# A change to a kernel

A Trainium2 kernel in raw Bass. Each change is traced through the code before it is run; then its result is given, and at the end why.

## The inputs

From the reference program:

~~~python
D_MODEL = 1024
BATCH = 1
SEQ = 128
DEPTH = 2
DEC_BATCH = 1
DEC_SEQ = 256
PAST_LEN = 128
GRID_W = 64
N_MIXERS = 2
EPS = 1e-6
N_MOD = 9
D_FF = 2816
FFN_RES = 0.5
D_RNN = 1280
RG_BLOCKS = 10
RG_BLOCK = D_RNN // RG_BLOCKS
CONV_W = 4
CONV_PAD_L = (CONV_W - 1) // 2
RG_C = 8.0
GLA_HEADS = 4
GLA_QK = D_MODEL // 2
GLA_V = D_MODEL
GLA_DK = GLA_QK // GLA_HEADS
GLA_DV = GLA_V // GLA_HEADS
GLA_RANK = 16
GLA_TAU = 16.0
GLA_CHUNK = 32
GLA_IN = 2 * GLA_QK + 2 * GLA_V + 2 * GLA_RANK
kernel_name = "hybrid_rglru_gla_diffusion_step"
~~~

The reference program's inputs, by name, type and shape:

~~~text
x_prompt: float32 [1, 128, 1024]
x_sample: float32 [1, 256, 1024]
c: float32 [1, 1024]
state_rglru: float32 [1, 1, 2, 1280]
state_gla: float32 [1, 1, 2, 4, 128, 256]
c_ctx: float32 [1024]
ada_w: float32 [2, 1024, 9216]
ada_b: float32 [2, 9216]
norm_g: float32 [2, 3, 1024]
ffn_w_in: float32 [2, 2, 1024, 5632]
ffn_w_out: float32 [2, 2, 2816, 1024]
rg_w_in: float32 [1, 1024, 2560]
rg_conv_w: float32 [1, 4, 1280]
rg_conv_b: float32 [1, 1280]
rg_w_a: float32 [1, 2, 10, 128, 128]
rg_b_a: float32 [1, 2, 1280]
rg_w_i: float32 [1, 2, 10, 128, 128]
rg_b_i: float32 [1, 2, 1280]
rg_lambda: float32 [1, 2, 1280]
rg_w_out: float32 [1, 1280, 1024]
gla_w_in: float32 [1, 1024, 3104]
gla_w_g2: float32 [1, 2, 16, 512]
gla_b_g: float32 [1, 2, 512]
gla_norm: float32 [1, 1024]
gla_w_out: float32 [1, 1024, 1024]
final_norm: float32 [1024]
~~~

## The kernel

This version passes the check below. Parts that the changes do not touch are left out, as marked.

~~~python
from contextlib import ExitStack
import numpy as np
import concourse.bass as bass
from concourse import mybir
F32 = mybir.dt.float32
F32R = mybir.dt.float32r
U8 = mybir.dt.uint8
ACT = mybir.ActivationFunctionType
ALU = mybir.AluOpType
P = 128
D = 1024
DC = D // P
TP, TS = 128, 256
T = TP + TS
GROUPS = [(0, TP, 0), (TP, TS, 1)]
GRID_W = 64
ROWS = TS // GRID_W
EPS = 1e-6
N_MOD = 9
DF = 2816
FC = DF // P
DR = 1280
RC = DR // P
CW = 4
HEADS = 4
DV = 256
RANK = 16
TAU = 16.0
QSCALE = float(P) ** -0.5
NT = T // P
LEVELS = [64, 32, 16, 8, 4, 2, 1]
NLEV = len(LEVELS)
RG_SEQ = [("x", 0), ("x", 1), ("x", 2), ("x", 3), ("x", 4), ("x", 5), ("g", 0), ("b", 0), ("g", 2), ("x", 6),
          ("b", 1), ("g", 3), ("x", 7), ("b", 2), ("g", 4), ("b", 3), ("x", 8), ("b", 4), ("g", 5), ("x", 9),
          ("g", 6), ("b", 5), ("b", 6), ("b", 7), ("g", 7), ("b", 8), ("b", 9), ("g", 8)]
RG_AT = {item: n for n, item in enumerate(RG_SEQ)}
HALF_AHEAD_OF = {("x", 5): 0, ("b", 9): 8}
GATE_PAIRS = (0, 8)
GATES_BEFORE = [0, 4, 7, 10, 13, 16, 19, 22, 25, 29]
X_BANK = [0, 1, 2, 3, 0, 1, 0, 1, 0, 1]
X_AFTER_CONV = {4: 1, 5: 2, 6: 5, 7: 6, 8: 7, 9: 8}
B_BANK = [2, 3, 2, 3, 2, 3, 0, 2, 3, 1]
B_AFTER_CONV = {0: 3, 1: 4, 6: 9, 9: 10}
B_AFTER_GELU = {2: 1, 3: 2, 4: 3, 5: 4, 7: 5, 8: 6}
def gates_of(m):
    return (m, m + 1) if m in GATE_PAIRS else (m,)
def block_of(m):
    return RG_AT["g", m] if ("g", m) in RG_AT else RG_AT["g", m - 1]
RING = 4
KH = FC // 2
WMAX = KH * P
PHASES = [("ffn_in0", 2 * FC, DC * P), ("ffn_out0", 2 * DC, WMAX), ("rg", len(RG_SEQ), DC * P),
          ("rg_out", DC, RC * P),
          ("ffn_in1", 2 * FC, DC * P), ("ffn_out1", 2 * DC, WMAX),
          ("ffn_in2", 2 * FC, DC * P), ("ffn_out2", 2 * DC, WMAX),
          ("gla_qk", DC, DC * P), ("gla_v", DC, DC * P), ("gla_r", DC, DC * P), ("gla_out", DC, DC * P),
          ("ffn_in3", 2 * FC, DC * P), ("ffn_out3", 2 * DC, WMAX)]
BASE, WIDTH, COUNT = {}, [], {}
for _name, _n, _w in PHASES:
    assert _n % RING == 0
# ... lines 61 to 66 stand in the diff
ADA_TURN = [6, 4, 4]
ADA_LAST = [2, 4, 4]
ADA_IN = [ADA_TURNS * ADA_TURN[f] + ADA_LAST[f] for f in range(3)]
ADA_OUT = 2 * DC
ADA_OUT_AT = [0, 0, 1, 1, 1, 2, 1, 1, 1, 2, 1, 1, 1, 1, 1, 1]
assert sum(ADA_OUT_AT) == ADA_OUT
assert ADA_START + sum(ADA_IN) + 3 * ADA_OUT == 2 * ADA_PER_LAYER
ADA_RING = 2
SMALL = {}
_at = 0
for _name, _w in [("c", 2 * DC), ("ada_b", 2 * ADA_PER_LAYER), ("norm_g", 6 * DC), ("final_g", DC),
                  ("conv_w", RC * CW), ("conv_b", RC), ("gate_b", 4 * RC), ("lam", 2 * RC), ("h0", 2 * RC),
                  ("gla_b", 2 * HEADS), ("gla_g", DC), ("wz", DC * 2 * RANK), ("ident", P)]:
    SMALL[_name] = (_at, _at + _w)
    _at += _w
SMALL_W = _at
def build(nc, d):
    ctx = ExitStack()
    def sb(name, shape, dt=F32, scope=None):
        return (scope or ctx).enter_context(nc.sbuf_tensor(name, shape, dt))
    def sem(name):
        return ctx.enter_context(nc.semaphore(name))
    with ctx:
        x = sb("x", [P, DC, T])
        raw = sb("raw", [P, RING, WMAX])
        w_hi_sb = sb("w_hi_sb", [P, RING, WMAX], F32R)
        w_lo_sb = sb("w_lo_sb", [P, RING, WMAX], F32R)
        ada_raw = sb("ada_raw", [P, ADA_RING, DC * P])
        small = sb("small", [P, SMALL_W])
        sb("gap", [P, 2 * DC])
        mod_all = sb("mod_all", [P, 2 * ADA_PER_LAYER, 2])
        mod = mod_all[:, :, :].rearrange("p (l j) c -> p l j c", l=2)
        mod_turn = sb("mod_turn", [P, max(ADA_TURN), 2])
        gain = sb("gain", [P, 6, DC, 2])
        halfgate = sb("halfgate", [P, 4, DC, 2])
        ones = sb("ones", [P, P])
        eps = sb("eps", [P, 1])
        rgc = sb("rgc", [P, 12, 2 * RC])
        rg_state = sb("rg_state", [P, 2, RC])
        tmp_a = sb("tmp_a", [P, 2, T])
        tmp_b = sb("tmp_b", [P, 2, T])
        spare = sb("spare", [P, 8])
        scr = sb("scr", [P, 4, T])
        ss, sq, sq_last = (scr[:, j, :] for j in range(3))
        diag = scr[:, 3, :].rearrange("p (a b) -> p a b", a=NT)
        rstd = sb("rstd", [P, HEADS * NT])
        hbuf_scope = ExitStack()
        h_hi = sb("h_hi", [P, DC, T], F32R, hbuf_scope)
# ... lines 115 to 167 left out
        at = 4 * DV
        bl = extra[:, at:at + 4 * HEADS].rearrange("p (h j) -> p h j", h=HEADS)
        ebl = extra[:, at + 4 * HEADS:at + 6 * HEADS].rearrange("p (h j) -> p h j", h=HEADS)
        at += 6 * HEADS
        zT = extra[0:2 * RANK, at:at + T]
# ... lines 173 to 212 left out
        w_loaded = [sem(f"w_loaded{s}") for s in range(RING)]
        w_hi = sem("w_hi")
        w_split = sem("w_split")
        w_used = sem("w_used")
        drained = sem("drained")
        ada_loaded = [sem(f"ada_loaded{s}") for s in range(ADA_RING)]
        ada_first_loaded = [sem(f"ada_first_loaded{s}") for s in range(ADA_START // 2)]
        ada_used = sem("ada_used")
        csil_ready = sem("csil_ready")
        ada_half = sem("ada_half")
        turn_taken = sem("turn_taken")
        crow_loaded = sem("crow_loaded")
        crow_ready = sem("crow_ready")
        consts = sem("consts")
        x_ready = sem("x_ready")
        x_sample = sem("x_sample")
        sq_sample = sem("sq_sample")
        y_sample = sem("y_sample")
        h_prompt = sem("h_prompt")
        pool_seq = sem("pool_seq")
        dve_seq = sem("dve_seq")
        act_seq = sem("act_seq")
        sq_made = sem("sq_made")
        sq_added = sem("sq_added")
        sum_done = sem("sum_done")
        std_ready = sem("std_ready")
        sq_ready = sem("sq_ready")
        factor_ready = sem("factor_ready")
        rinv_ready = sem("rinv_ready")
        y_ready = sem("y_ready")
        hhi_ready = sem("hhi_ready")
        h_ready = sem("h_ready")
        silu_ready = sem("silu_ready")
        ahi_ready = sem("ahi_ready")
        a_ready = sem("a_ready")
        tap_ready = sem("tap_ready")
        conv_step = sem("conv_step")
        conv_done = sem("conv_done")
        xchi_ready = sem("xchi_ready")
        xc_ready = sem("xc_ready")
        gate_done = sem("gate_done")
        tanh_a = sem("tanh_a")
        tanh_i = sem("tanh_i")
        gate_read = sem("gate_read")
        rg_root = sem("rg_root")
        rg_p = sem("rg_p")
        rg_q = sem("rg_q")
        rg_u = sem("rg_u")
        rg_first = sem("rg_first")
# ... lines 262 to 267 stand in the diff
        rg_yready = sem("rg_yready")
        rgc_ready = sem("rgc_ready")
        gelu_ready = sem("gelu_ready")
        z_done = sem("z_done")
        z_copied = sem("z_copied")
        zz_done = sem("zz_done")
        sp_ready = sem("sp_ready")
        neg_b_ready = sem("neg_b_ready")
        zz_drained = sem("zz_drained")
        b_ready = sem("b_ready")
        v_copied = sem("v_copied")
        d_ready = sem("d_ready")
        d_by_dve = sem("d_by_dve")
        e_ready = sem("e_ready")
        qkt_ready = sem("qkt_ready")
        s_done = sem("s_done")
        s_drained = sem("s_drained")
        bl_ready = sem("bl_ready")
        ei_ready = sem("ei_ready")
        kbar_ready = sem("kbar_ready")
        qe_ready = sem("qe_ready")
        q_ready = sem("q_ready")
        ofactor = sem("ofactor")
        obc = sem("obc")
        kt_done = sem("kt_done")
        kt_copied = sem("kt_copied")
        u_done = sem("u_done")
        u_copied = sem("u_copied")
        st_ready = sem("st_ready")
        o_done = sem("o_done")
        o_copied = sem("o_copied")
        r_copied = sem("r_copied")
        state_out = sem("state_out")
        r_tanh = sem("r_tanh")
        v_taken = sem("v_taken")
        half_g = sem("half_g")
        osum_done = sem("osum_done")
        ostd = sem("ostd")
        osg = sem("osg")
        og = sem("og")
        oghi = sem("oghi")
        og_ready = sem("og_ready")
        class Seq:
            def __init__(self, eng, s):
                self.eng, self.s, self.n, self.i, self.per = eng, s, 0, None, 0
            def value(self):
                return self.n if self.i is None else self.i * self.per + self.n
            def mark(self, ins):
# ... lines 316 to 323 left out
        STAGE_BEFORE = [None, "ffn_out0", "rg_out", "ffn_out1", "ffn_out2", "gla_out", "ffn_out3"]
# ... lines 325 to 364 left out
        def _(sp):
            def load_block(src, i, b):
                s = b % RING
                sp.dma_start(raw[:, s, 0:src.shape[2]],
                             src[bass.ds(RING * i + b, 1)].rearrange("a p k -> p (a k)")).then_inc(w_loaded[s], 16)
            def phase(name, src):
                base = BASE[name]
                start = 0 if base else 2
                with sp.Fori(start, COUNT[name] // RING) as i:
                    for b in range(RING):
                        sp.wait_ge(w_split, RING * i + (base + b - RING + 1))
                        load_block(src, i, b)
# ... lines 377 to 391 left out
            sp.wait_ge(w_split, 1)
            load_block(d["ffn_in"][0], 0, RING)
            sp.dma_start(extra[:, :], d["c_row"].to_broadcast([P, 2 * D])).then_inc(crow_loaded, 16)
            for b in range(RING + 1, 2 * RING):
                sp.wait_ge(w_split, b - RING + 1)
                load_block(d["ffn_in"][0], 0, b)
            phase("ffn_in0", d["ffn_in"][0])
            phase("ffn_out0", d["ffn_out"][0])
            for n, (kind, m) in enumerate(RG_SEQ):
                s, g = n % RING, len(gates_of(m))
                sp.wait_ge(w_split, BASE["rg"] + n - RING + 1)
                if kind == "g":
                    sp.dma_start(raw[:, s, 0:g * 4 * P].rearrange("p (a k) -> p a k", a=g),
                                 d["rg_gates"][m:m + g].rearrange("a p k -> p a k")).then_inc(w_loaded[s], 16)
                else:
                    sp.dma_start(raw[:, s, 0:DC * P], d["rg_in"][2 * m + (kind == "b")]).then_inc(w_loaded[s], 16)
            phase("rg_out", d["rg_out"])
            for f in (1, 2):
                phase(f"ffn_in{f}", d["ffn_in"][f])
                phase(f"ffn_out{f}", d["ffn_out"][f])
            for name in ("gla_qk", "gla_v", "gla_r", "gla_out"):
                phase(name, d[name])
                if name == "gla_qk":
                    sp.wait_ge(ada_used, 2 * ADA_PER_LAYER)
                    sp.dma_start(ada_raw[:, :, :].rearrange("p a b -> p (a b)"), d["s0"]).then_inc(s0_loaded, 16)
            phase("ffn_in3", d["ffn_in"][3])
            phase("ffn_out3", d["ffn_out"][3])
            for m in range(DC):
                sp.wait_ge(h_ready, 8 * 6 + m + 1)
                sp.dma_start(d["y"][:, m, :], y_out[:, m, :]).then_inc(out_done, 16)
            sp.wait_ge(out_done, 16 * DC)
            sp.wait_ge(state_out, 16 * (HEADS + 1))
        @block.gpsimd
        def _(pool):
            seq = Seq(pool, pool_seq)
            pool.memset(csil[:, :, :], 0.0).then_inc(csil_cleared, 1)
            pool.memset(ones[:, :], 1.0).then_inc(consts, 1)
            pool.memset(eps[:, :], EPS).then_inc(consts, 1)
            pool.memset(reset[:, :], 1.0).then_inc(consts, 1)
            pool.wait_ge(consts, 3)
            pool.memset(reset[:, :].rearrange("p (n t) -> p n t", t=P)[:, :, 0:1], 0.0).then_inc(consts, 1)
            def ada_run(first, n):
                with pool.Fori(0, n // ADA_RING) as i:
                    for b in range(ADA_RING):
                        pool.wait_ge(ada_used, ADA_RING * i + (first + b - ADA_RING + 1))
                        pool.wait_ge(consts, 1)
                        pool.dma_start(ada_raw[:, b, :],
                                       d["ada_w"][bass.ds(ADA_RING * i + (first + b), 1)].rearrange("a p k -> p (a k)")
                                       ).then_inc(ada_loaded[b], 16)
            def ada_load(n):
                pool.wait_ge(ada_used, n - ADA_RING + 1)
                pool.dma_start(ada_raw[:, n % ADA_RING, :], d["ada_w"][n]).then_inc(ada_loaded[n % ADA_RING], 16)
            def low_y(m):
# ... lines 445 to 450 stand in the diff
                n_ada += ADA_IN[f]
                if f == 0:
                    pool.wait_ge(w_used, BASE["ffn_out0"])
                    pool.dma_start(mask_in, d["masks"]).then_inc(masks_loaded, 16)
                for n in range(n_ada, n_ada + ADA_OUT):
# ... lines 456 to 461 stand in the diff
                pool.wait_ge(b_ready, 2 * hd + 2)
                for l, s in enumerate(LEVELS):
                    n = hd * NLEV + l
                    if of_dve(n):
                        continue
                    if n >= 4:
                        pn = n - 4
                        pool.wait_ge(s_done, pn // NLEV * (NLEV + 1) + pn % NLEV + 2)
                    f, b, eq, ek, ref_f, ref_b = halves(hd, s, n)
                    nc.gpsimd.tensor_tensor(eq[:, :, 1, :], f[:, :, 1, :], ref_f, ALU.subtract)
                    nc.gpsimd.tensor_tensor(eq[:, :, 0, :], b[:, :, 0, :], ref_b, ALU.subtract)
                    nc.gpsimd.tensor_tensor(ek[:, :, 0, :], ref_f, f[:, :, 0, :], ALU.subtract)
                    nc.gpsimd.tensor_tensor(ek[:, :, 1, :], ref_b, b[:, :, 1, :], ALU.subtract).then_inc(d_ready, 1)
        @block.tensor
        def _(pe):
            def tile(out, slot, ks, hi, lo, start, stop, at=0):
                for j, k in enumerate(ks):
                    w = slice((at + j) * P, (at + j + 1) * P)
                    pe.matmul(out, w_hi_sb[:, slot, w], hi[k], start=start and j == 0, stop=False)
                    pe.matmul(out, w_hi_sb[:, slot, w], lo[k], start=False, stop=False)
                    last = pe.matmul(out, w_lo_sb[:, slot, w], hi[k], start=False,
                                     stop=stop and j == len(ks) - 1)
                return last
            h_chunks = ([h_hi[:, k, :] for k in range(DC)], [h_lo[:, k, :] for k in range(DC)])
            a_chunks = ([a_hi[:, k, :] for k in range(FC)], [a_lo[:, k, :] for k in range(FC)])
            y_chunks = ([y_hi[:, k, :] for k in range(RC)], [y_lo[:, k, :] for k in range(RC)])
            def keep_busy(n, out=bank[7]):
                for _ in range(n):
                    pe.matmul(out[:, 0:P], ones[:, :], ident, start=True, stop=True)
            def first_sums(q):
                pe.wait_ge(sq_added, (DC - 2) * (q + 1))
                for t in range(NT):
                    pe.matmul(sum_ps[:, t:t + 1], ss[:, t * P:(t + 1) * P], ones[:, 0:1], start=t == 0, stop=False)
            def norm_sums(q):
                if q:
                    first_sums(q)
                    keep_busy(2)
                if q:
                    pe.wait_ge(sq_sample, q)
                for t in (1, 2, 0):
                    if t == 0:
                        pe.wait_ge(sq_ready, q + 1)
                    last = pe.matmul(sum_ps[:, t:t + 1], sq_last[:, t * P:(t + 1) * P], ones[:, 0:1], start=False,
                                     stop=t == 0)
                last.then_inc(sum_done, 1)
            def first_norm_sums():
                pe.wait_ge(sq_added, DC - 2)
                for j in range(2):
# ... lines 510 to 530 left out
            def arriving(base, ks, chunks, hi_ready, ready, n0, early=5, bank=bank, together=RING):
                for b in range(together):
                    pe.wait_ge(w_split, base + b + 1)
                for k in range(early):
# ... lines 535 to 538 left out
                    for b in range(together):
                        pe.matmul(bank[b][:, 0:T], w_hi_sb[:, b, w], chunks[0][k], start=k == 0, stop=False)
                        pe.matmul(bank[b][:, 0:T], w_lo_sb[:, b, w], chunks[0][k], start=False, stop=False)
                    pe.wait_ge(ready, n0 + k + 1)
                    for b in range(together):
                        pe.matmul(bank[b][:, 0:T], w_hi_sb[:, b, w], chunks[1][k], start=False, stop=False)
                pe.wait_ge(ready, n0 + len(ks))
                for b in range(together):
                    tile(bank[b][:, 0:T], b, ks[early:], *chunks, False, True, early).then_inc(w_used, 1)
                for b in range(together, RING):
                    pe.wait_ge(w_split, base + b + 1)
                    tile(bank[b][:, 0:T], b, ks, *chunks, True, True).then_inc(w_used, 1)
            def one_tile_blocks(name, chunks, ks, hi_ready, ready, n0, early=5, together=RING):
                base, n = BASE[name], COUNT[name]
# ... lines 553 to 557 left out
                with pe.Fori(1, n // RING) as i:
                    for b in range(RING):
                        pe.wait_ge(drained, RING * i + (base + b - RING + 1))
                        pe.wait_ge(w_split, RING * i + (base + b + 1))
                        tile(bank[b][:, 0:T], b, ks, *chunks, True, True).then_inc(w_used, 1)
# ... lines 563 to 574 left out
            def first_tiles():
                def part(k, tiles):
                    w = slice(k * P, (k + 1) * P)
                    pe.wait_ge(hhi_ready, k + 1)
                    for b in tiles:
                        if k == 0:
                            pe.wait_ge(w_split, b + 1)
                        pe.matmul(bank[b][:, 0:T], w_hi_sb[:, b, w], h_chunks[0][k], start=k == 0, stop=False)
                        pe.matmul(bank[b][:, 0:T], w_lo_sb[:, b, w], h_chunks[0][k], start=False, stop=False)
                    pe.wait_ge(h_ready, k + 1)
                    for b in tiles:
                        last = pe.matmul(bank[b][:, 0:T], w_hi_sb[:, b, w], h_chunks[1][k], start=False, stop=k == DC - 1)
                        if k == DC - 1:
                            last.then_inc(w_used, 1)
# ... lines 589 to 610 left out
                pe.wait_ge(w_split, RING)
                tile(bank[fourth][:, 0:T], fourth, range(3), *h_chunks, True, False)
                part(DC - 1, three)
                tile(bank[fourth][:, 0:T], fourth, range(3, DC), *h_chunks, False, True, 3).then_inc(w_used, 1)
            def ffn_out(f):
                base, n = BASE[f"ffn_out{f}"], COUNT[f"ffn_out{f}"]
                with pe.Fori(0, n // RING) as i:
                    for b in range(RING):
# ... lines 619 to 623 left out
                        pe.wait_ge(w_split, RING * i + (base + b + 1))
                        tile(bank[t][:, 0:T], b, range(KH * half, KH * half + KH), *a_chunks,
                             half == 0, half == 1).then_inc(w_used, 1)
# ... lines 627 to 634 left out
            base = BASE["rg"]
            pe.wait_ge(drained, base)
            arriving(base, range(DC), h_chunks, hhi_ready, h_ready, DC, DC - 1, bank, RING - 1)
            def gate_tiles(mm):
                n = block_of(mm)
                pe.wait_ge(w_split, BASE["rg"] + n + 1)
                pe.wait_ge(xc_ready, mm + 1)
                at = 4 * (mm - RG_SEQ[n][1])
                for t, out in enumerate((6, 7, 4, 5)):
# ... lines 644 to 647 left out
                    last = tile(bank[out][:, 0:T], n % RING, [0], [xc_hi[:, mm % 3, :]], [xc_lo[:, mm % 3, :]],
                                True, True, at + t)
                    if t == 3 and mm == gates_of(RG_SEQ[n][1])[-1]:
                        last.then_inc(w_used, 1)
                    else:
                        last.then_inc(gate_done, 1)
            for n, (kind, m) in enumerate(RG_SEQ):
                if n < RING:
                    continue
                if (kind, m) in HALF_AHEAD_OF:
                    gate_tiles(HALF_AHEAD_OF[kind, m])
                pe.wait_ge(w_split, base + n + 1)
                if kind == "g":
                    for mm in gates_of(m):
# ... lines 662 to 664 left out
                if kind == "x":
# ... lines 666 to 673 left out
                tile(bank[out][:, 0:T], n % RING, range(DC), *h_chunks, True, True).then_inc(w_used, 1)
            base = BASE["rg_out"]
# ... lines 676 to 679 left out
            for b in range(RING, DC):
                pe.wait_ge(w_split, base + b + 1)
                tile(bank[b - RING][:, 0:T], b % RING, range(RC), *y_chunks, True, True).then_inc(w_used, 1)
# ... lines 683 to 685 left out
            base = BASE["gla_qk"]
# ... lines 687 to 694 left out
            for b in range(RING, DC):
                pe.wait_ge(drained, base + b - RING + 1)
                pe.wait_ge(w_split, base + b + 1)
                tile(bank[b % RING][:, 0:T], b % RING, range(DC), *h_chunks, True, True).then_inc(w_used, 1)
# ... lines 699 to 707 left out
            def value_part(b, t):
                base = BASE["gla_v"]
                if t == 0:
                    pe.wait_ge(w_split, base + b + 1)
# ... lines 712 to 717 left out
                for half in range(2):
                    out = bank[V_BANKS[2 * t + half]][:, :]
                    c = slice(512 * half, 512 * half + 512)
                    pe.matmul(out, h_hi[:, b, tok], w_hi_sb[:, s, c], start=b == 0, stop=False)
                    pe.matmul(out, h_hi[:, b, tok], w_lo_sb[:, s, c], start=False, stop=False)
                    last = pe.matmul(out, h_lo[:, b, tok], w_hi_sb[:, s, c], start=False, stop=b == DC - 1)
                if t == NT - 1:
                    last.then_inc(w_used, 1)
            def r_part(b, half):
                if half == 0:
# ... lines 728 to 731 left out
                    pe.wait_ge(w_split, BASE["gla_r"] + b + 1)
                ks = range(DC // 2 * half, DC // 2 * half + DC // 2)
                last = tile(bank[b % 2][:, 0:T], b % RING, ks, *h_chunks, half == 0, half == 1, ks[0])
                if half:
                    last.then_inc(w_used, 1)
# ... lines 737 to 825 left out
                        chunk_states(STATE_AT.index(s))
                    if levels:
                        level(levels.pop(0))
                    r_part(s - DC, 1)
                for n in levels:
                    level(n)
                if s in SUM_AT:
                    output_sums(SUM_AT.index(s), s - DC + 1)
                if s in OUT_AT:
                    outputs(OUT_AT.index(s))
                if s in TURN_AT:
                    turn_keys(TURN_AT.index(s))
            spread(2)
            output_sums(HEADS - 1, DC)
            base = BASE["gla_out"]
            og_chunks = ([og_hi[:, k, :] for k in range(DC)], [og_lo[:, k, :] for k in range(DC)])
            pe.wait_ge(r_copied, DC - 1)
            pe.wait_ge(st_ready, HEADS)
            pe.wait_ge(u_copied, HEADS)
            for b in range(RING - 1):
                pe.wait_ge(w_split, base + b + 1)
            for k in range(DC):
                if k == 4:
                    spread(HEADS - 1)
                w = slice(k * P, (k + 1) * P)
                pe.wait_ge(oghi, k + 1)
                for b in range(RING - 1):
                    out = bank[GLA_OUT_BANK[b]][:, 0:T]
                    pe.matmul(out, w_hi_sb[:, b, w], og_chunks[0][k], start=k == 0, stop=False)
                    pe.matmul(out, w_lo_sb[:, b, w], og_chunks[0][k], start=False, stop=False)
                pe.wait_ge(og_ready, k + 1)
                for b in range(RING - 1):
                    last = pe.matmul(bank[GLA_OUT_BANK[b]][:, 0:T], w_hi_sb[:, b, w], og_chunks[1][k], start=False,
                                     stop=k == DC - 1)
                    if k == DC - 1:
                        last.then_inc(w_used, 1)
            pe.wait_ge(r_copied, DC)
            for b in range(RING - 1, DC):
                pe.wait_ge(w_split, base + b + 1)
                if b >= RING:
                    pe.wait_ge(drained, base + b - RING + 1)
                tile(bank[GLA_OUT_BANK[b % RING]][:, 0:T], b % RING, range(DC), *og_chunks, True, True).then_inc(w_used, 1)
            ffn(3, 5)
            norm(6)
        @block.scalar
        def _(act):
            A = nc.scalar.activation
            seq = Seq(act, act_seq)
# ... lines 874 to 879 stand in the diff
                w = WIDTH[n]
                A(w_hi_sb[:, s, 0:w], raw[:, s, 0:w], ACT.Copy).then_inc(w_hi, 1)
            def ahead(n):
                if n + RING < BLOCKS:
                    hi_of(n + RING)
            def norm_stats(q):
                nc.scalar.preload_act_table_set("sqrt_and_others")
                act.wait_ge(x_sample, q)
                A(sq_last[:, TP:T], x[:, DC - 1, TP:T], ACT.Square).then_inc(sq_sample, 1)
                act.wait_ge(x_ready, DC * q)
                A(sq_last[:, 0:TP], x[:, DC - 1, 0:TP], ACT.Square).then_inc(sq_ready, 1)
                norm_std(q)
            def norm_std(q):
                act.wait_ge(sum_done, q + 1)
                A(rstd[:, 0:NT], sum_ps, ACT.Sqrt, bias=eps[:, :], scale=1.0 / D).then_inc(std_ready, 1)
            def first_mods(k):
                act.wait_ge(row_turned, k + 1)
                if k == 0:
                    act.wait_ge(gain_base, 1)
                A(gain[:, 0, k, :], turned[:, k % 4, 0:2], ACT.Identity, bias=gain0[:, k, :],
                  scale=norm_g[:, 0, k:k + 1])
                A(mod_all[:, k, :], turned[:, k % 4, 32:34], ACT.Identity,
                  bias=ada_b[:, k:k + 1]).then_inc(first_mod, 1)
            def first_high(k):
                act.wait_ge(xr_ready, k + 1)
                act.wait_ge(first_mod, k + 1)
                for t0, n, g in GROUPS:
                    last = A(h_hi[:, k, t0:t0 + n], xr[:, k, t0:t0 + n], ACT.Identity, bias=mod_all[:, k, g:g + 1],
                             scale=gain[:, 0, k, g:g + 1])
                last.then_inc(hhi_ready, 1)
            def high_h(q, m):
                layer, j = layer_of(q)
                if m:
                    act.wait_ge(y_ready, DC * q + m + 1)
                else:
                    act.wait_ge(y_sample, q + 1)
                for t0, n, g in GROUPS if m else GROUPS[1:]:
                    shift = mod[:, layer, 3 * j * DC + m, g:g + 1]
                    last = A(col_major(h_hi[:, m, t0:t0 + n], q, n), row_major(tmp_a[:, m % 2, t0:t0 + n], q, n),
                             ACT.Identity, bias=shift)
                last.then_inc(hhi_ready, 1)
            def first_phase():
                act.wait_ge(small_loaded, 16)
                act.wait_ge(csil_cleared, 1)
                A(csil[:, :, 0:2], csm, ACT.Silu).then_inc(csil_ready, 1)
                nc.scalar.preload_act_table_set("sqrt_and_others")
                for m in range(DC // 2):
# ... lines 927 to 946 left out
            def norm_apply(q, tables):
# ... lines 948 to 950 left out
                for m in range(DC):
                    high_h(q, m)
                    if m == LATE:
                        ahead(BASE[STAGE_BEFORE[q]] + COUNT[STAGE_BEFORE[q]] - 1)
# ... lines 955 to 957 left out
            def ffn_in(f):
                base = BASE[f"ffn_in{f}"]
                def turn(i, first=FC - 2):
                    off = 0 if i is None else i
                    for p in range(2):
                        pp = first + p if i is None else p
                        act.wait_ge(w_used, off * RING + (base + 2 * pp + 1))
# ... lines 965 to 973 left out
                        act.wait_ge(drained, off * RING + (base + 2 * pp + 2))
# ... lines 975 to 991 left out
            def only_weights(name, q=None, per=1):
                for b in range(COUNT[name] - 1):
                    ahead(BASE[name] + b)
# ... lines 995 to 1041 left out
            def r_gate(b):
                act.wait_ge(w_used, BASE["gla_r"] + b + 1)
# ... lines 1044 to 1061 left out
            base = BASE["rg"]
            act.wait_ge(rgc_ready, 4)
            def centre_tap(m):
                act.wait_ge(w_used, base + RG_AT["x", m] + 1)
# ... lines 1066 to 1069 left out
            def high_xc(m):
# ... lines 1071 to 1073 left out
                elif m > 3:
                    act.wait_ge(w_used, base + block_of(m - 3) + 1)
                A(xc_hi[:, m % 3, :], xc[:, m % 4, :], ACT.Copy).then_inc(xchi_ready, 1)
            def gates(m):
# ... lines 1078 to 1084 left out
                for dr in range(2):
                    if dr == 1 and m == gates_of(RG_SEQ[n][1])[-1]:
                        act.wait_ge(w_used, base + n + 1)
# ... lines 1088 to 1102 left out
            def gelu(m):
                act.wait_ge(w_used, base + RG_AT["b", m] + 1)
# ... lines 1105 to 1160 left out
            centre_tap(8)
            ahead(base + 17)
            gates(5)
            nc.scalar.preload_act_table_set("sqrt_and_others")
            root(4)
            root(5)
            high_xc(7)
            high_y(1)
            centre_tap(9)
            ahead(base + 18)
            high_xc(8)
            nc.scalar.preload_act_table_set("gelu_apprx_tanh_and_others")
            gelu(4)
            ahead(base + 19)
            gelu(5)
            ahead(base + 20)
            high_xc(9)
            nc.scalar.preload_act_table_set("exp_and_others")
            gates(6)
            ahead(base + 21)
            ahead(base + 22)
            high_y(2)
            gates(7)
            ahead(base + 23)
            nc.scalar.preload_act_table_set("sqrt_and_others")
            root(6)
            ahead(base + 24)
            ahead(base + 25)
            root(7)
            nc.scalar.preload_act_table_set("exp_and_others")
            gates(8)
            ahead(base + 26)
            gates(9)
            ahead(base + 27)
            high_y(3)
            nc.scalar.preload_act_table_set("sqrt_and_others")
            root(8)
            root(9)
            nc.scalar.preload_act_table_set("gelu_apprx_tanh_and_others")
            gelu(6)
            high_y(4)
            gelu(7)
            gelu(8)
            gelu(9)
            high_y(5)
            high_y(6)
            high_y(7)
            high_y(8)
            high_y(9)
            act.wait_ge(rg_kept, RC)
            act.dma_start(d["rg_state"], rg_state[:, :, :]).then_inc(state_out, 16)
            only_weights("rg_out", 2, 1)
            norm(2, "silu_and_others")
            ffn_in(1)
            only_weights("ffn_out1", 3, 2)
            norm(3, "silu_and_others")
            ffn_in(2)
            only_weights("ffn_out2", 4, 2)
            norm(4, "natural_log_exp_and_others")
            act.dma_start(wg2[:, :, :], d["wg2"]).then_inc(wg2_loaded, 16)
            for b in range(RING):
                ahead(BASE["gla_qk"] + b)
            act.wait_ge(z_done, 1)
            A(zT, bank[4][0:2 * RANK, 0:T], ACT.Copy).then_inc(z_copied, 1)
            for b in range(RING, DC):
                n = BASE["gla_qk"] + b
                act.wait_ge(w_used, n + 1)
                act.wait_ge(drained, n)
                A(qk[:, b // 2, b % 2, :], bank[b % RING][:, 0:T], ACT.Copy,
                  scale=1.0 if b % 2 else QSCALE).then_inc(drained, 1)
                ahead(n)
                for u0 in ZZ_AT[b - RING][::2]:
                    made = seq.value()
                    for u in (u0, u0 + 1):
                        act.wait_ge(zz_done, u + 1)
                        if u >= 4:
                            act.wait_ge(b_ready, u - 3)
                        seq.mark(A(zz_tmp[u % 4], bank[4 + u % 4][:, 0:T], ACT.Abs,
                                   bias=gla_b[:, u % 2, u // 2:u // 2 + 1]))
                    act.wait_ge(neg_b_ready, 1)
                    for u in (u0, u0 + 1):
                        A(zz_neg[:, u, :], bank[4 + u % 4][:, 0:T], ACT.Relu, bias=neg_b[:, u % 2, u // 2:u // 2 + 1],
                          scale=-1.0).then_inc(zz_drained, 1)
                    for u in (u0, u0 + 1):
                        act.wait_ge(act_seq, made + 1 + u % 2)
                        seq.mark(A(zz_tmp[u % 4], zz_tmp[u % 4], ACT.Exp, scale=-1.0))
                    for u in (u0, u0 + 1):
                        act.wait_ge(act_seq, made + 3 + u % 2)
                        A(zz_tmp[u % 4], zz_tmp[u % 4], ACT.Ln, bias=1.0).then_inc(sp_ready, 1)
                if b >= DC - 2:
                    level_exp(LEVELS_AT[0][b - DC + 3])
            for s in range(2 * DC):
                if s == DC:
                    nc.scalar.preload_act_table_set("exp_and_others")
                if s - 1 in OUT_AT:
                    copy_outputs(OUT_AT.index(s - 1))
                if s - 1 in TURN_AT:
                    copy_keys(TURN_AT.index(s - 1))
                if s in TURN_AT:
                    key_factors(TURN_AT.index(s))
                for n in LEVELS_AT[s + 1][:2]:
                    level_exp(n)
                if s in STATE_AT:
                    copy_states(STATE_AT.index(s))
                if s == 2 * DC - 1:
                    for m in range(4):
                        high_og(m)
                    nc.scalar.preload_act_table_set("exp_and_others")
                    r_gate(DC - 1)
                    nc.scalar.preload_act_table_set("sqrt_and_others")
                    og_std(HEADS, (HEADS - 1) * NT, HEADS * NT, osum_ps[HEADS - 1])
                    for m in (4, 5):
                        high_og(m)
                    ahead(BASE["gla_v"] + s)
                    break
                ahead(BASE["gla_v"] + s)
                if s == DC - 1:
                    act.wait_ge(w_used, BASE["gla_r"])
                    for j in range(3):
                        A(vt[:, j // 2, 512 * (j % 2):512 * (j % 2) + 512], bank[V_BANKS[j]][:, :], ACT.Copy
                          ).then_inc(v_copied, 1)
                if s >= DC:
                    r_gate(s - DC)
                for n in LEVELS_AT[s + 1][2:]:
                    level_exp(n)
                if s == SUM_AT[-1]:
                    nc.scalar.preload_act_table_set("sqrt_and_others")
                    og_std(HEADS - 1, 0, (HEADS - 1) * NT, bank[1][:, T:T + (HEADS - 1) * NT])
            for m in (6, 7):
                high_og(m)
            only_weights("gla_out", 5, 1)
            norm(5, "silu_and_others")
            ffn_in(3)
            only_weights("ffn_out3", 6, 2)
            norm_stats(6)
        @block.vector
        def _(dve):
            V = nc.vector
            seq = Seq(dve, dve_seq)
            def lo_of(n, i=None):
# ... lines 1301 to 1307 stand in the diff
                if n + RING < BLOCKS:
                    lo_of(n + RING)
            def take_mods(j0, j1, n, src=None):
                dve.wait_ge(ada_used, n)
                bias = ada_b[:, j0:j1].rearrange("p (j a) -> p j a", a=1).to_broadcast([P, j1 - j0, 2])
                out = mod_all[:, j0:j1, :]
                seq.step(V.tensor_tensor(out, out if src is None else src, bias, ALU.add))
            def ada_block(w, out, n, done, before):
                if before is not None:
                    dve.wait_ge(done, before)
                V.tensor_tensor_reduce(wide[:, :], w, crow[:, 0, :], 1.0, 0.0, ALU.mult, ALU.add,
                                       accum_out=out[:, 0:1]).then_inc(ada_half, 1)
                dve.wait_ge(ada_half, n + 1)
                V.tensor_tensor_reduce(wide[:, :], w, crow[:, 1, :], 1.0, 0.0, ALU.mult, ALU.add,
                                       accum_out=out[:, 1:2]).then_inc(done, 1)
            def ada_at(first, b, i=None, per=0):
                n = first + b
                s = n % ADA_RING
                off = 0 if i is None else per * i
                dve.wait_ge(ada_loaded[s], (0 if i is None else i * (16 * per // ADA_RING))
                            + 16 * ((n - ADA_START) // ADA_RING + 1))
                ada_block(ada_raw[:, s, :], mod_all[:, n, :] if i is None else mod_turn[:, b, :],
                          off + (n - ADA_START), ada_used, off + n)
            def make_gain(q):
                layer, j = layer_of(q)
                g = norm_g[:, q, :].rearrange("p (k a) -> p k a", a=1).to_broadcast([P, DC, 2])
                seq.step(V.scalar_tensor_tensor(gain[:, q, :, :], mod[:, layer, (3 * j + 1) * DC:(3 * j + 2) * DC, :],
                                                1.0, g, ALU.add, ALU.mult))
            def make_halfgate(f):
                layer, j = f // 2, 2 * (f % 2)
                seq.step(V.tensor_scalar(halfgate[:, f, :, :], mod[:, layer, (3 * j + 2) * DC:(3 * j + 3) * DC, :],
                                         0.5, None, ALU.mult))
            def norm_stats(q):
                dve.wait_ge(std_ready, q + 1)
                V.reciprocal(rstd[:, 0:NT], rstd[:, 0:NT]).then_inc(factor_ready, 1)
            def norm(q, first=None, n=0):
                norm_stats(q)
                if first is not None:
                    take_mods(first, first + n, first + n)
                if q == 2:
                    make_gain(2)
                if q == 3:
                    make_halfgate(2)
                if q == 4:
                    make_gain(5)
                    make_halfgate(3)
                norm_apply(q)
            def norm_apply(q):
# ... lines 1356 to 1362 left out
                for m in range(DC):
# ... lines 1364 to 1366 left out
                    if m == LATE:
                        ahead(BASE[STAGE_BEFORE[q]] + COUNT[STAGE_BEFORE[q]] - 1)
# ... lines 1369 to 1416 left out
            def first_phase():
# ... lines 1418 to 1420 left out
                V.sem_inc(y_sample, 1)
                V.sem_inc(h_prompt, 1)
# ... lines 1423 to 1449 left out
                V.sem_inc(ada_used, ADA_START)
            def ffn_in(f, ada=None):
                base = BASE[f"ffn_in{f}"]
# ... lines 1453 to 1464 left out
                def pair(i, p):
                    off = 0 if i is None else i
# ... lines 1467 to 1474 left out
                    dve.wait_ge(silu_ready, off * 4 + (FC * f + pp + 1))
                    dve.wait_ge(w_used, off * 2 * RING + (base + 2 * pp + 2))
                    dve.wait_ge(w_split, off * 2 * RING + min(base + 2 * pp + RING + 1, BLOCKS))
# ... lines 1478 to 1485 left out
                    dve.wait_ge(ahi_ready, off * 4 + (FC * f + pp + 1))
                    at = slice(pp, pp + 1) if i is None else bass.ds(i * 4 + p, 1)
                    lo, hi = (b[:, at, :].rearrange("p a t -> p (a t)") for b in (a_lo, a_hi))
# ... lines 1489 to 1492 left out
                if ada is not None:
                    V.sem_inc(turn_taken, 1)
# ... lines 1495 to 1515 left out
            def ffn_out(f, ada=None):
                base = BASE[f"ffn_out{f}"]
                for b in range(2 * DC):
# ... lines 1519 to 1523 left out
                    if b % 2:
                        m = b // 2
                        dve.wait_ge(w_used, base + b + 1)
# ... lines 1527 to 1529 left out
                        V.sem_inc(drained, 2)
# ... lines 1531 to 1534 left out
            def mixer_out(name, layer, q, norm_q, banks):
                base = BASE[name]
                for b in range(DC):
                    dve.wait_ge(w_used, base + b + 1)
# ... lines 1539 to 1541 left out
                    V.sem_inc(drained, 1)
# ... lines 1543 to 1575 left out
            base = BASE["rg"]
# ... lines 1577 to 1767 left out
            V.sem_inc(drained, len(RG_SEQ))
            mixer_out("rg_out", 0, 1, 2, [4, 5, 6, 7, 0, 1, 2, 3])
# ... lines 1770 to 1783 left out
            def take_qk(b):
                dve.wait_ge(w_used, BASE["gla_qk"] + b + 1)
                V.tensor_scalar(qk[:, b // 2, b % 2, :], bank[b % RING][:, 0:T], 1.0 if b % 2 else QSCALE, None,
                                ALU.mult).then_inc(drained, 1)
            for b in range(RING):
                take_qk(b)
                ahead(BASE["gla_qk"] + b)
            for b in range(RING, DC):
                ahead(BASE["gla_qk"] + b)
# ... lines 1793 to 1847 left out
            def take_values(j):
                dve.wait_ge(w_used, BASE["gla_r"])
# ... lines 1850 to 1878 left out
            for s in range(2 * DC):
# ... lines 1880 to 1908 left out
                ahead(BASE["gla_v"] + s)
# ... lines 1910 to 1922 left out
            ahead(BASE["gla_v"] + 2 * DC - 1)
# ... lines 1924 to 1926 left out
            V.sem_inc(drained, 2 * DC)
# ... lines 1928 to 1932 left out
def lay_out(i):
# ... lines 1934 to 1958 left out
    o["rg_in"] = c_(np.stack([w[1], w[0]], axis=1).reshape(2 * RC, P, DC * P))
    g = np.stack([i["rg_w_a"][0], i["rg_w_i"][0]])
    o["rg_gates"] = c_(g.transpose(2, 3, 0, 1, 4).reshape(RC, P, 4 * P))
    o["rg_out"] = m_tiles(i["rg_w_out"][0])
# ... lines 1963 to 1984 left out
def kernel(**inputs):
# ... lines 1986 to 1989 left out
    d = {k: nc.dram_tensor(f"in_{k}", v.shape, mybir.dt.from_np(v.dtype), kind="ExternalInput").ap()
         for k, v in arrays.items()}
    outs = {"y": (P, DC, T), "rg_state": (P, 2, RC), "gla_state": (HEADS, P, 2, DV)}
    for k, s in outs.items():
        d[k] = nc.dram_tensor(f"out_{k}", s, F32, kind="ExternalOutput").ap()
# ... lines 1995 to 1997 left out
    rg = r["out_rg_state"].transpose(1, 2, 0).reshape(1, 1, 2, DR)
    gla = r["out_gla_state"].transpose(2, 0, 1, 3).reshape(1, 1, 2, HEADS, P, DV)
    c_ = np.ascontiguousarray
    return c_(y[None, :TP]), c_(y[None, TP:]), c_(rg), c_(gla)
~~~

## The check

Each version is built for the chip and then run in the instruction-level simulator with its race detector on. The run must end, and the outputs must be finite and agree with the reference within bounds. A version can fail by a data race, a semaphore race, a deadlock, NaN or inf, wrong values, a read of memory that it has not written, or a refusal by the build. The simulator fills memory that was never written with NaN and refuses most reads of bytes that still belong to an earlier tile. The race detector takes semaphore waits and drains, with what follows from them, as order. Queue order serves between TensorE's matmuls and transposes, except in the row-tile case below; on another engine it does not order a compute instruction's write after an earlier compute instruction's read, whatever the distance. It also counts as data races, when nothing orders them, two engines on one PSUM bank and 32-partition quadrant, reads included; two matmuls from different row tiles of one tiling mode into one bank and quadrant; and two Pool instructions in which different Q7 cores both read or both write the same 16 partitions, the cores being counted from each operand's start partition. A wait on an engine's compute instruction covers its earlier compute instructions. Most reads of SBUF or PSUM bytes last written under another tensor's name are refused, padding included.

## Change 1, to the kernel above

~~~diff
--- before.py
+++ after.py
@@ -61,6 +61,7 @@
     BASE[_name], COUNT[_name] = len(WIDTH), _n
     WIDTH += [_w] * _n if _name != "rg" else [DC * P if k != "g" else 4 * P * len(gates_of(m)) for k, m in RG_SEQ]
 BLOCKS = len(WIDTH)
+CAST = [BASE["rg"] + n for n in (8, 12, 14, 15, 16, 17, 18, 19)]
 ADA_PER_LAYER = N_MOD * DC
 ADA_START = 2 * DC
 ADA_TURNS = (FC - 2) // 4
@@ -262,6 +263,7 @@
         rg_cut = sem("rg_cut")
         rg_scanned = sem("rg_scanned")
         rg_kept = sem("rg_kept")
+        w_cast = [sem(f"w_cast{s}") for s in range(RING)]
         rg_sum = sem("rg_sum")
         rg_yc = sem("rg_yc")
         rg_yhi = sem("rg_yhi")
@@ -445,6 +447,18 @@
                 pool.wait_ge(rg_yhi, m + 1)
                 nc.gpsimd.tensor_tensor(y_lo[:, m, :], y32[:, m, :], y_hi[:, m, :].bitcast(F32),
                                         ALU.subtract).then_inc(rg_yready, 1)
+            def cast_block(at):
+                s, n = at % RING, at - BASE["rg"]
+                kind, m = RG_SEQ[n]
+                pool.wait_ge(w_used, at - RING + 1)
+                w = w_hi_sb[:, s, 0:WIDTH[at]]
+                if kind == "g":
+                    g = len(gates_of(m))
+                    w = w.rearrange("p (a k) -> p a k", a=g)
+                    src = d["rg_gates"][m:m + g].rearrange("a p k -> p a k")
+                else:
+                    src = d["rg_in"][2 * m + (kind == "b")]
+                pool.dma_start(w, src).then_inc(w_cast[s], 16)
             n_ada = ADA_START
             for f in (0, 1, 2):
                 ada_run(n_ada, ADA_IN[f])
@@ -456,6 +470,8 @@
                     ada_load(n)
                 n_ada += ADA_OUT
                 if f == 0:
+                    for n in CAST:
+                        cast_block(n)
                     for m in range(RC):
                         low_y(m)
             for hd in range(HEADS):
@@ -874,6 +890,9 @@
             def hi_of(n, i=None, per=0):
                 s = n % RING
                 off = 0 if i is None else i
+                if n in CAST:
+                    act.sem_inc(w_hi, 1)
+                    return
                 act.wait_ge(w_loaded[s], off * 16 + 16 * (n // RING + 1))
                 if i is not None or n >= RING:
                     act.wait_ge(w_used, off * RING + (n - RING + 1))
@@ -1301,7 +1320,11 @@
                 s = n % RING
                 off = 0 if i is None else i
                 w = WIDTH[n]
-                dve.wait_ge(w_hi, off * 2 * RING + (n + 1))
+                if n in CAST:
+                    dve.wait_ge(w_loaded[s], 16 * (n // RING + 1))
+                    dve.wait_ge(w_cast[s], 16 * len([c for c in CAST if c <= n and c % RING == s]))
+                else:
+                    dve.wait_ge(w_hi, off * 2 * RING + (n + 1))
                 V.tensor_tensor(w_lo_sb[:, s, 0:w], raw[:, s, 0:w], w_hi_sb[:, s, 0:w].bitcast(F32),
                                 ALU.subtract).then_inc(w_split, 1)
             def ahead(n):
~~~

### Trace

1. The hunks in order.
 - `CAST` lists eight rg blocks: offsets 8, 12, 14, 15, 16, 17, 18 and 19.
 - `w_cast` adds four semaphores, one per ring slot.
 - `cast_block` on Pool waits on `w_used`, then DMAs a DRAM weight block into `w_hi_sb[:, s, ...]` and adds 16 to `w_cast[s]`.
 - The Pool program runs all eight casts after the f == 0 ada loads and before `low_y`.
 - ACT's `hi_of` replaces the wait and the Copy for those blocks by `act.sem_inc(w_hi, 1)`.
 - DVE's `lo_of` waits on `w_loaded[s]` and `w_cast[s]` in place of `w_hi` for those blocks.

2. Numbers. The counts before rg are `2 * FC` = 44 and `2 * DC` = 16, so `BASE["rg"]` is 60, a multiple of 4. CAST is 68, 72, 74, 75, 76, 77, 78, 79. The slots are 0, 0, 2, 3, 0, 1, 2, 3. Widths: block 68 is ("g", 2), 512 elements; block 72 is ("x", 7), 1024; block 74 is ("g", 4), 512; block 78 is ("g", 5), 512. GATE_PAIRS holds only 0 and 8, so every cast gate block has g = 1. The loop phases before and after contain none of these numbers, so `n in CAST` cannot skip a Fori body.

3. Is the DMA legal? Source `d["rg_in"][2 * m + (kind == "b")]` is [128, 1024] fp32 and the destination is [128, 1024] F32R. The Trainium skill's DMA page says a float32r destination always casts, and that a casting DMA must be issued from GpSimd. `pool.dma_start` is that queue. The gate source `[m:m + g].rearrange("a p k -> p a k")` is [128, 1, 512], matching the rearranged destination. Source and destination indices match SP's loads of the same blocks. This closes.

4. Can the DMA overwrite live bytes of `w_hi_sb`? For block 68 Pool waits for `w_used` >= 65, so PE has finished block 64 in slot 0. PE used block 64 only after `w_split` >= 65, so DVE's read of its high part is finished too. For 79 the wait is 76, which covers block 75 in slot 3. DVE's write of `w_lo_sb` for 79 follows `w_cast`, which follows the same `w_used` wait. This closes.

5. Are the `w_cast` counts right? Slot 0 needs 16 for 68, 32 for 72 and 48 for 76. Slot 1 needs 16 for 77. Slot 2 needs 16 for 74 and 32 for 78. Slot 3 needs 16 for 75 and 32 for 79. Can two DMAs of one slot overlap and meet each other's wait? The DMA of 72 waits for `w_used` >= 69; PE's block 68 needs DVE's split, which needed `w_cast[0]` >= 16. The same chain holds for 72 to 76, 74 to 78 and 75 to 79, so only one is in flight per slot.

6. What of `raw`? SP still loads the block, and DVE's new wait for block 68 is `w_loaded[0]` >= 16 * 18 = 288. ACT no longer reads it. SP reloads slot 0 for 72 after `w_split` >= 69, after DVE's read. For a non-cast block such as 80, DVE waits `w_hi`, and ACT's Copy has waited for `w_loaded`. This closes.

7. Can Pool's new position deadlock? Its eight waits end at `w_used` >= 76. The earlier ada loads are consumed during ffn_in0 and ffn_out0. `low_y` comes after the casts and produces `y_lo`, which PE reads through `y_chunks` in rg_out, after all rg blocks. Parts of the rg bodies are left out, but no printed wait inside them takes `rg_yready`. PE's block 68 needs only the Pool cast behind `w_used` >= 65. No cycle is seen.

8. Now `act.sem_inc(w_hi, 1)`. Final totals hold: each block contributes one increment. But is the increment a completion signal for earlier Copies? The PSUM page of the Trainium skill says semaphore operations are sequencer-only, and that the sequencer waits only for prior engine instructions to be dispatched, not completed. The increment of a Copy written as `A(w_hi_sb...).then_inc(w_hi, 1)` fires at completion. So the two kinds of increment on one semaphore need something else to order them.

9. Take block 67, ("b", 0), from `ahead(63)`, and block 68 from `ahead(64)`. Before the Copy of 67, `w_hi` is 67. DVE waits for `w_hi` >= 68 to split block 67. If the sequencer's increment for 68 fires while the Copy of 67 is still in flight, `w_hi` becomes 68 through the wrong increment. DVE then reads `w_hi_sb` slot 3 during ACT's write. The same pattern occurs at 71 then 72, and, unless an unprinted ACT wait comes between, at 73 then 74. Unless such a wait comes, the increments for both 74 and 75 could run ahead; 76 to 79 only lengthen the run.

10. Does a wait between those ACT instructions close it? It would have to cover the Copy of 67 itself, or a later ACT instruction. The ACT body around `ahead(base + 3)` and `ahead(base + 4)` is left out. `centre_tap(4)` contains `act.wait_ge(w_used, base + RG_AT["x", m] + 1)`, which is `w_used` >= 65. PE's block 64 needs `w_split` >= 65 and hence only the high part of 64, not of 67. That wait does not cover the Copy of 67. The printed tail has `ahead(base + 21)` and `ahead(base + 22)` adjacent, so the schedule need not separate two calls by a completion wait. `hi_of` itself returns before any wait in the cast branch, so no order is made locally.

11. Could the DVE side be protected anyway? For block 67, `lo_of` still has `dve.wait_ge(w_hi, off * 2 * RING + (n + 1))` and nothing else. No wait on the Copy appears there. Other lines use `V.sem_inc(drained, 1)` after DVE work, but their surroundings are left out and do not settle completion order for ACT.

12. Weighing. The DMA type, slot reuse, `w_cast` counts and `raw` reuse all close, and no deadlock is seen. What remains is the bare sequencer increment on `w_hi` after a Copy that increments the same semaphore on completion. A wait for 68, 72 or 74 can be met by different increments, unless an unprinted ACT wait orders them. The resulting overlap on `w_hi_sb` is its consequence, so the semaphore race is ranked first. An unseen ACT wait at all three places could still order them. The forecast is a semaphore race, with moderate confidence.

Verdict before the run: it fails with a semaphore race (chance of passing: 42 in 100).

### Result

The version failed with a semaphore race.

~~~text
SemaphoreRace: Activation (I-5687) increments semaphore 120:w_hi from 68 to 69 and is not ordered after DVE (I-7624)'s wait for it >= 66, which can be met by Activation (I-5676) (incremented it to 66) and also by this update: on hardware the wait may pass after either.
~~~

## Trying a fix

Steps 8 and 9 found this. Activation's `act.sem_inc(w_hi, 1)` for block 68 gives 69, unordered after I-5676, block 65's increment to 66, for which DVE waits. Each bare increment must follow completion of all earlier ones; a wait in `hi_of` supplies this for all eight blocks.

~~~diff
--- before.py
+++ after.py
@@ -892,4 +892,5 @@
                 off = 0 if i is None else i
                 if n in CAST:
+                    act.wait_ge(w_hi, n)
                     act.sem_inc(w_hi, 1)
                     return
~~~

Before block n, `w_hi` has exactly n increments, all from Activation, so the wait can be met and orders the bare increment after every completed Copy that a DVE wait counted. Block 68 waits for 68, which also covers blocks 65 to 67. No count changes, and Activation waits only for its own earlier work. The remaining risk is a fault hidden behind this one, such as the rounding of the DMA cast or an ordering in left-out lines. Chance of passing: 82 in 100.

The patched version passed the check.

The run confirms that the added wait removes the reported race and that no second fault appears in the simulator; the patched version was not run on a chip. The patch cures the fault and leaves all eight casts and every count as they were. It gives up Activation's freedom to run ahead of unfinished Copies at blocks 68 and 72. No other printed place needs mending.

## Why change 1 failed

The rule is that an increment is safe for a wait when it is ordered after that wait, or after the increments that the wait counted. Before the change every block's increment of `w_hi` was attached to its Copy, so it came on completion and in queue order. The Trainium skill's PSUM page says that a sequencer operation waits only for dispatch. On a chip DVE could then subtract a `w_hi_sb` slot whose Copy is unfinished (not run).

The trace in hindsight. The cause was reached in steps 8 to 10. Step 9 worked out block 67's wait for 68, and step 12 listed "A wait for 68, 72 or 74"; the message names block 65's wait with the same increment of block 68, so the reach was wider than the trace listed. The doubt in steps 10 and 12, that an unprinted ACT wait might supply order, is settled for the reported pair: none does. Step 7's finding of no cycle rested partly on left-out bodies; the patched version keeps the casts in that place and ends. No second fault showed.

To carry over. When a completion-attached increment is replaced by a bare `sem_inc` on the same semaphore, check, for every earlier wait whose threshold it could help reach and not only the adjacent one, that it is ordered after that wait or after the increments that the wait counted; program order behind in-flight Copies does not supply that.
